# A change to a kernel

A Trainium2 kernel in raw Bass. Each change is traced through the code before it is run; then its result is given, and at the end why.

## The inputs

From the reference program:

~~~python
D_MODEL = 1024
BATCH = 1
SEQ = 256
DEPTH = 2
CHUNK = 64
MIX_WIDTH = D_MODEL
RWKV_HEADS = 8
RWKV_HEAD_DIM = 64
RWKV_WIDTH = RWKV_HEADS * RWKV_HEAD_DIM
DECAY_LORA = 64
ICL_LORA = 64
GATE_LORA = 128
RWKV_IN = 3 * RWKV_WIDTH + DECAY_LORA + ICL_LORA + GATE_LORA
RET_HEADS = 4
RET_QK_DIM = 64
RET_V_DIM = 128
RET_QK_WIDTH = RET_HEADS * RET_QK_DIM
RET_V_WIDTH = RET_HEADS * RET_V_DIM
RET_IN = 2 * RET_QK_WIDTH + 2 * RET_V_WIDTH
PROJ_WIDTH = RWKV_IN + RET_IN
D_FF = 2816
ROPE_BASE = 10000.0
NORM_EPS = 1e-6
LN_X_EPS = 64e-5
HEAD_DIM = 64
A_Q_HEADS = 8
A_KV_HEADS = 2
A_GROUP = A_Q_HEADS // A_KV_HEADS
WINDOW = 128
BLOCK = 128
ROPE_THETA = 500000.0
ROPE_DIM = HEAD_DIM // 4
A_WIDTH = A_Q_HEADS * HEAD_DIM
KV_WIDTH = A_KV_HEADS * HEAD_DIM
B_GROUPS = 8
B_GROUP_DIM = 64
B_WIDTH = B_GROUPS * B_GROUP_DIM
CHUNK_2 = 128
EVEN_IN_WIDTH = A_WIDTH + 2 * KV_WIDTH + 2 * B_WIDTH
EVEN_MIX_WIDTH = A_WIDTH + B_WIDTH
POOL_WINDOWS = (2, 4, 8, 16)
MEM_LEN = 256
def setup_inputs(seed=0):
    out = dict(first_inputs(seed))
    for name, value in second_inputs(seed + 1).items():
        if name != "x":
            out[name + "_2"] = value
    return out
def setup_inputs(seed=0):
    import zlib
    import numpy as np
    out = dict(_drawn_inputs(seed))
    spreads = {}
    factors = {'ln_x_b': 2.745,
     'l0_sinks_2': 8.0,
     'l0_sgu_ln_g_2': 2.97,
     'l0_sgu_ln_b_2': 8.0,
     'l1_ln3_b_2': 2.861}
    for name, (base, spread) in spreads.items():
        noise = np.random.default_rng([zlib.crc32(name.encode()), seed]).standard_normal(out[name].shape)
        drawn = base * np.exp(spread * noise) if base else spread * noise
        out[name] = __import__('jax').numpy.asarray(drawn.astype(out[name].dtype))
    for name, factor in factors.items():
        out[name] = (out[name] * factor).astype(out[name].dtype)
    return out
~~~

## The kernel

This version passes the check below. Parts that the changes do not touch are left out, as marked.

~~~python
from contextlib import ExitStack
import numpy as np
import concourse.bass as bass
from concourse import mybir
F32 = mybir.dt.float32
F32R = mybir.dt.float32r
BF16 = mybir.dt.bfloat16
I32 = mybir.dt.int32
ALU = mybir.AluOpType
ACT = mybir.ActivationFunctionType
AX = mybir.AxisListType
ds = bass.ds
P = 128
D = 1024
S = 256
NT = S // P
KB = D // P
DEPTH = 2
# ... lines 19 to 40 left out
T_POOL = T2 + T2_SMALL
T_ALL = T_POOL + 4 * NT * S
ALPHA = (2.0 * DEPTH) ** 0.25
W0 = 448
# ... lines 45 to 51 left out
def tables():
    t = np.zeros((P, T_ALL), np.float64)
# ... lines 54 to 84 left out
    for g, win in enumerate(POOLS):
        for n in range(NT):
            js = np.arange(P)[:, None] + n * P
            c0 = T_POOL + (g * NT + n) * S
# ... lines 89 to 91 left out
CR = 2
def both_blocks(nc, A, out):
    ctx = ExitStack()
    with ctx:
        def sb(name, shape, dt=F32):
            return ctx.enter_context(nc.sbuf_tensor(name, shape, dt))
        def sem(name):
            return ctx.enter_context(nc.semaphore(name))
# ... lines 100 to 103 left out
        xTh = sb("xTh", [P, KB, S], F32R)
        xTl = sb("xTl", [P, KB, S], F32R)
# ... lines 106 to 121 left out
        proj = sb("proj", [P, NT, PROJ])
        par = sb("par", [P, 5, RW])
        RA = sb("RA", [P, 5376])
# ... lines 125 to 160 left out
        pool_t = h2[:, 2048:4096].rearrange("p (g t n) -> p g t n", g=4, t=NT)
# ... lines 162 to 186 left out
        memT = tlf[:, 0:2048].rearrange("p (k s) -> p k s", k=KB)
        kT = tlf[:, 2048:4096].rearrange("p (k s) -> p k s", k=KB)
        vM = RA[:, 0:2048].rearrange("p (t n) -> p t n", t=NT)
# ... lines 190 to 197 left out
        sgw = RB[:, 4608:5632].rearrange("p (g n) -> p g n", g=SG)
        sgT = gt[:].rearrange("p t n -> p (t n)").rearrange("p (g n) -> p g n", g=SG)
        px = RB[:, 0:2048].rearrange("p (a n) -> p a n", a=2 * XH)
        pxT = RB[:, 2048:4096].rearrange("p (h m s) -> p h m s", h=XH, m=NT)
        mapT = xn[:].rearrange("p t n -> p (t n)").rearrange("p (k s) -> p k s", k=KB)
        tab_in = sem("tab_in")
        gain_in = [sem(f"gain_in{n}") for n in range(2)]
        norm_done = sem("norm_done")
        rs_asked = sem("rs_asked")
        rs_given = sem("rs_given")
        xn_ready = sem("xn_ready")
        xT_psum = sem("xT_psum")
# ... lines 210 to 215 stand in the diff
        used = [sem(f"{m}_used") for m in ("gate", "up", "down")]
        silu_ready = sem("silu_ready")
        h_ready = sem("h_ready")
        hT_ready = sem("hT_ready")
        chunk_in = [sem(f"chunk_in{n}") for n in range(4)]
        chunk_hi = sem("chunk_hi")
        chunk_lo = sem("chunk_lo")
        chunk_used = sem("chunk_used")
        group_done = sem("group_done")
        group_out = sem("group_out")
        vec = sem("vec")
        setup = sem("setup")
# ... lines 228 to 273 left out
        pool_in = sem("pool_in")
# ... lines 275 to 303 left out
        acc_free = sem("acc_free")
# ... lines 305 to 318 left out
        def _(sp):
            sp.dma_start(tab[:], A["tables"][:, 0:T_RES]).then_inc(tab_in, 16)
            sp.dma_start(x[:], A["x"][0].rearrange("(t p) d -> p t d", p=P)).then_inc(tab_in, 16)
            def chunk_load(q, n4, src):
                hold(sp, chunk_used, 4 * n4 + q % 4 + 1)
                sp.dma_start(chunk_raw(q, src.shape[1], src.shape[2]), src).then_inc(chunk_in[q % 4], 16)
            def step_load(m, turn, j, src):
                hold(sp, lo_done[m], 2 * turn + j + 1)
# ... lines 327 to 329 left out
                sp.dma_start(dst, src).then_inc(raw_in[m][j], 16)
            def ffn_load(wg, wu, wd, l, t0):
                with sp.Fori(0, TURNS_FFN) as g:
# ... lines 333 to 337 left out
            def steps_split(steps):
                for m in range(2):
                    hold(sp, lo_done[m], steps + CR)
            def chunks_multiplied(chunks):
                hold(sp, chunk_used, chunks + 4)
            with sp.Fori(0, DEPTH) as l:
                hold(sp, norm_done, 3 * l + 1)
                sp.dma_start(gain[:, 0], A["ffn1_norm"][l].partition_broadcast(P)).then_inc(gain_in[0], 16)
                sp.dma_start(gain[:, 1], A["mix_norm"][l].partition_broadcast(P)).then_inc(gain_in[1], 16)
                w_in = A["w_in"][l].rearrange("(k p) n -> p k n", p=P)
                ffn_load(A["ffn1_w_gate"], A["ffn1_w_up"], A["ffn1_w_down"], l, 2 * TURNS_FFN * l)
                steps_split(2 * STEPS_FFN * l + STEPS_FFN)
                for c in range(4):
                    chunk_load(c, 10 * l, w_in[:, 2 * c:2 * c + 2, 0:GW])
                hold(sp, norm_done, 3 * l + 2)
                sp.dma_start(gain[:, 0], A["ffn2_norm"][l].partition_broadcast(P)).then_inc(gain_in[0], 16)
                sp.dma_start(mu, A["shift_mu"][l].partition_broadcast(P)).then_inc(param_in, 16)
                for n, name in enumerate(("w0", "a0", "k_k", "k_a")):
                    sp.dma_start(par[:, n], A[name][l].partition_broadcast(P)).then_inc(param_in, 16)
                sp.dma_start(par[:, 4], A["r_k"][l].rearrange("h n -> (h n)").partition_broadcast(P)).then_inc(param_in, 16)
                sp.dma_start(WL[0:64], A["w_lora_up"][l]).then_inc(param_in, 16)
                sp.dma_start(WL[64:128], A["a_lora_up"][l]).then_inc(param_in, 16)
                sp.dma_start(GL, A["g_lora_up"][l]).then_inc(param_in, 16)
                sp.dma_start(dist, A["tables"][:, T_DIST:T2].rearrange("p (h n) -> p h n", h=RETH)).then_inc(param_in, 16)
                with sp.Fori(1, 8) as g:
                    for c in range(4):
                        chunk_load(c, 10 * l + g, w_in[:, 2 * c:2 * c + 2, ds(g * GW, GW)])
                hold(sp, group_out, 10 * l + 8 + CR)
                sp.wait_ge(zero_row, l + 1)
                sp.dma_start(prev[1:P], proj[0:P - 1, :, 0:RWKV_IN]).then_inc(shift_in, 16)
                sp.dma_start(prev[0:1, 1], proj[P - 1:P, 0, 0:RWKV_IN]).then_inc(shift_in, 16)
                w_out = A["w_out"][l].rearrange("(k p) n -> p k n", p=P)
                for c in range(4):
                    chunk_load(c, 10 * l + 8, w_out[:, 2 * c:2 * c + 2, 0:512])
                hold(sp, tilde, l + 1)
                sp.dma_start(par[:, 0], A["ln_x_w"][l].partition_broadcast(P)).then_inc(ln_in, 16)
                sp.dma_start(par[:, 1], A["ln_x_b"][l].partition_broadcast(P)).then_inc(ln_in, 16)
# ... lines 375 to 377 left out
                ffn_load(A["ffn2_w_gate"], A["ffn2_w_up"], A["ffn2_w_down"], l, 2 * TURNS_FFN * l + TURNS_FFN)
            hold(sp, norm_done, 3 * DEPTH + 1)
            sp.dma_start(gain[:, 0], A["final_norm"].partition_broadcast(P)).then_inc(gain_in[0], 16)
            def by_row(w):
                return w.rearrange("(k p) n -> p k n", p=P)
            q = 40 * DEPTH
            def load2(w, c0, width):
                nonlocal q
                for c in range(4):
                    chunk_load(q, q // 4, by_row(w)[:, 2 * c:2 * c + 2, c0:c0 + width])
                    q += 1
            for dst, src in (
                (pf[:, 0:T2_SMALL], A["tables"][:, T2:T2 + T2_SMALL]),
                (sinks, A["l0_sinks_2"].partition_broadcast(P)),
                (rbias, A["router_bias_2"].partition_broadcast(P)),
                (pscale, A["l1_pool_scale_2"].rearrange("(k p) -> p k", p=P)),
                (sgb, A["l0_sgu_b_2"].rearrange("g t -> t g")),
                (rw, by_row(A["router_w_2"])),
                (sgu_g, A["l0_sgu_ln_g_2"].partition_broadcast(P)),
                (sgu_bb, A["l0_sgu_ln_b_2"].partition_broadcast(P)),
                (pos_i, A["positions_2"][0].rearrange("(t p) -> p t", p=P)),
                (sgw, A["l0_sgu_w_2"].rearrange("g t s -> t g s")),
                (mem, A["mem_2"][0].rearrange("(t p) d -> p t d", p=P)),
            ):
                sp.dma_start(dst, src, allow_slow_non_contiguous=True).then_inc(par2_in, 16)
# ... lines 403 to 415 stand in the diff
                for name in ("w_out", "xq", "xo"):
                    for j in range(2):
                        load2(w[name], j * 512, 512)
                chunks_multiplied(q)
                t0 = 4 * TURNS_FFN + NE * TURNS_E * l
                with sp.Fori(0, NE) as e:
                    for tt in range(TURNS_E):
                        for j in range(2):
                            turn = t0 + TURNS_E * e + tt
                            cols = slice((2 * tt + j) * P, (2 * tt + j + 1) * P)
                            step_load(0, turn, j, w["e_gate"][e].rearrange("(k p) f -> p k f", p=P)[:, :, cols])
                            step_load(1, turn, j, w["e_up"][e].rearrange("(k p) f -> p k f", p=P)[:, :, cols])
                            step_load(2, turn, j, w["e_down"][e, cols, :])
            sp.wait_ge(norm_done, 3 * DEPTH + 8)
            sp.dma_start(out[0].rearrange("(t p) d -> p t d", p=P), x[:]).then_inc(out_done, 16)
            sp.wait_ge(out_done, 16)
        @block.gpsimd
        def _(pool):
# ... lines 434 to 437 left out
            with pool.Fori(0, DEPTH) as l:
# ... lines 439 to 457 left out
            with pool.Fori(6 * DEPTH, 6 * DEPTH + 8) as n:
                rsqrt(n)
        @block.scalar
        def _(act):
            def turn_rows(r, dst):
                for b in (0, 2):
                    act.wait_ge(xT_psum, 4 * r + b + 1)
                    nc.scalar.activation(dst[:, 2 * b:2 * b + 2, :], PS[:, 4 + b, :], ACT.Copy).then_inc(xT_act, 2)
            def turn_split(r):
                for b in range(4):
                    act.wait_ge(xT_psum, 4 * r + b + 1)
                    nc.scalar.activation(xTh[:, 2 * b:2 * b + 2, :].rearrange("p k s -> p (k s)"), PS[:, 4 + b, :], ACT.Copy).then_inc(xT_act, 1)
            def split(m, turn, j):
                act.wait_ge(raw_in[m][j], 16 * turn + 16)
                act.wait_ge(used[m], 2 * turn + j + 1)
                nc.scalar.activation(whi[:, m], raw[:, m, j], ACT.Copy).then_inc(hi_done[m], 1)
# ... lines 474 to 476 left out
            def split_chunk(n4, c, width):
                act.wait_ge(chunk_in[c], 16 * n4 + 16)
                act.wait_ge(chunk_used, 4 * n4 + c + 3)
                nc.scalar.activation(whi[:, c % 2, 0:2 * width], raw[:, c // 2, c % 2, 0:2 * width], ACT.Copy).then_inc(chunk_hi, 1)
# ... lines 481 to 506 left out
            with act.Fori(0, DEPTH) as l:
# ... lines 508 to 515 left out
                def evac_in(g, j):
                    act.wait_ge(group_done, 10 * l + g + 1 + CR)
                    nc.scalar.activation(proj[:, :, ds(g * GW, GW)], PS[:, 2 * j:2 * j + 2, 0:GW], ACT.Copy).then_inc(group_out, 1)
# ... lines 519 to 528 left out
                act.wait_ge(group_out, 10 * l + 8 + CR)
                nc.scalar.activation(proj[:, :, GCOL:PROJ], proj[:, :, GCOL:PROJ], ACT.Silu).then_inc(ret_g, 1)
                act.wait_ge(qkT_psum, l + 1)
                nc.scalar.activation(qkT.rearrange("p q t n -> p (q t n)"), PS[:, 4:6, :].rearrange("p b n -> p (b n)"),
                                     ACT.Copy).then_inc(qkT_ready, 1)
                act.wait_ge(ret_o, l + 1)
                nc.scalar.activation(xn[:, :, RW:2 * RW], PS[:, 0:2, :], ACT.Copy).then_inc(ret_oc, 1)
# ... lines 536 to 539 left out
                nc.scalar.activation(lT.rearrange("p b s -> p (b s)"), PS[:, 4, :], ACT.Copy).then_inc(lT_ready, 1)
                act.wait_ge(lora_out, l + 1)
                nc.scalar.activation(gt[:], PS[:, 6:8, :], ACT.Copy).then_inc(g_ready, 1)
# ... lines 543 to 551 left out
                for t in range(NT):
                    act.wait_ge(tr_psum, 2 * l + t + 1)
                    nc.scalar.activation(ART.rearrange("p q n -> p (q n)"), PS[:, 0:2, :].rearrange("p b n -> p (b n)"),
                                         ACT.Copy).then_inc(tr_act, 1)
                    act.wait_ge(av_psum, 2 * l + t + 1)
                    nc.scalar.activation(AV, PS[:, 0, :], ACT.Copy).then_inc(av_ready, 1)
                    for lev in range(1, 6):
                        for hf in range(2):
# ... lines 560 to 562 left out
                            nc.scalar.activation(QM[:, 4 * hf:4 * hf + 4, :].rearrange("p h n -> p (h n)"), PS[:, 2 + hf, :],
                                                 ACT.Copy).then_inc(q_ready, 1)
                    act.wait_ge(gT_psum, 2 * l + t + 1)
                    nc.scalar.activation(tl[:, 3, t], PS[:, 1, :], ACT.Copy).then_inc(gT_ready, 1)
                    for hf in range(2):
                        rows = slice(64 * hf, 64 * hf + 64)
                        act.wait_ge(u_psum, 4 * l + 2 * t + hf + 1)
                        nc.scalar.activation(U[rows], PS[rows, 2, :], ACT.Copy).then_inc(u_ready, 1)
                    act.wait_ge(y_psum, 2 * l + t + 1)
                    nc.scalar.activation(xn[:, t, 0:RW], PS[:, 1, :], ACT.Copy).then_inc(y_ready, 1)
# ... lines 573 to 580 left out
            def gains(k, g, b):
                act.wait_ge(norm_done, 3 * DEPTH + k + 2)
                act.dma_start(gain[:, 0], g.partition_broadcast(P)).then_inc(gain_in[0], 16)
                act.dma_start(gain[:, 1], b.partition_broadcast(P)).then_inc(gain_in[1], 16)
            def evac(n, dst):
                act.wait_ge(group_done, n + 1 + CR)
                b = 2 * (n % 2)
                nc.scalar.activation(dst, PS[:, b:b + 2, 0:dst.shape[2]] if len(dst.shape) == 3 else PS[:, b:b + 2, :], ACT.Copy)\
                    .then_inc(group_out, 1)
            def evac_turned(n, dst, j):
                act.wait_ge(group_done, n + 1 + CR)
                b = 2 * (n % 2)
                nc.scalar.activation(dst[:, 4 * j:4 * j + 4, :].rearrange("p k s -> p (k s)"), PS[:, b:b + 2, :].rearrange("p b n -> p (b n)"),
                                     ACT.Copy).then_inc(group_out, 1)
            q = 40 * DEPTH
            def split_chunks(count, width=512):
                nonlocal q
                for _ in range(count):
                    split_chunk(q // 4, q % 4, width)
                    q += 1
            split_chunks(2, W0)
            turn_split(8)
            turn_rows(9, memT)
            act.wait_ge(par2_in, 176)
            nc.scalar.activation(rwh[:], rw, ACT.Copy).then_inc(rw_split, 1)
            for l in range(DEPTH):
                gains(3 * l, A[f"l{l}_ln1_g_2"], A[f"l{l}_ln1_b_2"])
                n = 20 + 14 * l
                r = 10 if l == 0 else 15
                if l == 0:
                    for j in range(4):
                        split_chunks(4 if j < 3 else 2, W0)
                        evac(n + j, hid[:, :, j * W0:(j + 1) * W0])
                    n += 4
                    act.wait_ge(ang_ready, 1)
                    nc.scalar.activation(red, red, ACT.Sin).then_inc(sin_ready, 1)
# ... lines 617 to 637 stand in the diff
                    for half in range(2):
                        act.wait_ge(pT_psum, half + 1)
                        nc.scalar.activation(pTw[:, 4 * half:4 * half + 4].rearrange("p h b n -> p (h b n)"),
                                             PS[:, 3 * half:3 * half + 3, :].rearrange("p b n -> p (b n)"), ACT.Copy).then_inc(pT_ready, 1)
                    act.wait_ge(pv_psum, 1)
                    nc.scalar.activation(xn[:, :, 0:512], PS[:, 6:8, :], ACT.Copy).then_inc(pv_ready, 1)
                    split_chunks(2)
                    turn_split(r)
                    split_chunks(6)
                else:
                    split_chunks(2, S)
                    turn_split(r)
                    split_chunks(2, S)
                    split_chunks(8)
# ... lines 652 to 654 left out
                split_chunks(2)
                turn_split(r)
                gains(3 * l + 1, A[f"l{l}_ln2_g_2"], A[f"l{l}_ln2_b_2"])
                for j in range(2):
                    split_chunks(4 if j == 0 else 2)
                    evac_turned(n + j, qT, j)
                act.wait_ge(xe_asked, l + 1)
                nc.scalar.activation(px, px, ACT.Exp, scale=1.0 / 16).then_inc(xe_ready, 1)
                act.wait_ge(xpT_psum, l + 1)
                nc.scalar.activation(pxT.rearrange("p h m s -> p (h m s)"), PS[:, 0:4, :].rearrange("p b n -> p (b n)"), ACT.Copy)\
                    .then_inc(xpT_ready, 1)
                split_chunks(2)
                turn_split(r + 1)
                split_chunks(6)
                t0 = 4 * TURNS_FFN + NE * TURNS_E * l
                first_split(t0)
                turn_split(r + 2)
                gains(3 * l + 2, A[f"l{l}_ln3_g_2"], A[f"l{l}_ln3_b_2"])
                act.wait_ge(re_asked, l + 1)
                nc.scalar.activation(lg, lg, ACT.Exp).then_inc(re_ready, 1)
# ... lines 675 to 680 stand in the diff
            nc.vector.memset(zero[:], 0.0).then_inc(setup, 1)
            nc.vector.memset(rs_in[:], 1.0).then_inc(setup, 1)
            nc.vector.memset(neg_half[:], -0.5).then_inc(setup, 1)
            dve.wait_ge(setup, 3)
            dve.sem_inc(hT_ready, CR)
            dve.sem_inc(norm_done, 1)
            for m in range(3):
                dve.sem_inc(lo_done[m], CR)
            def rsqrt(n):
                dve.wait_ge(rs_given, n + 1)
            def rms(own, n, g, g_value, ask, dst=xn):
                for t in range(NT):
                    own(nc.vector.tensor_tensor_reduce(xn[:, t], x[:, t], x[:, t], 1.0, 0.0, ALU.mult, ALU.add, rs_in[:, t:t + 1]))
                nc.vector.tensor_scalar(rs_in[:, 0:2], rs_in[:, 0:2], 1.0 / D, 1e-6, ALU.mult, ALU.add).then_inc(rs_asked, 1)
                rsqrt(ask)
# ... lines 696 to 706 left out
            def turn_split(r):
                for b in range(4):
                    dve.wait_ge(xT_act, 4 * r + b + 1)
                    f = slice(2 * b, 2 * b + 2)
                    nc.vector.tensor_tensor(xTl[:, f, :].rearrange("p k s -> p (k s)"), PS[:, 4 + b, :],
                                            xTh[:, f, :].rearrange("p k s -> p (k s)").bitcast(F32), ALU.subtract).then_inc(xT_dve, 1)
# ... lines 713 to 717 left out
            def split_chunk(ns, c, width):
                dve.wait_ge(chunk_hi, 4 * ns + c + 1)
                nc.vector.tensor_tensor(wlo[:, c % 2, 0:2 * width], raw[:, c // 2, c % 2, 0:2 * width],
                                        whi[:, c % 2, 0:2 * width].bitcast(F32), ALU.subtract).then_inc(chunk_lo, 1)
            def split(m, turn, j):
                dve.wait_ge(hi_done[m], 2 * turn + j + 1)
                nc.vector.tensor_tensor(wlo[:, m], raw[:, m, j], whi[:, m].bitcast(F32), ALU.subtract).then_inc(lo_done[m], 1)
            def step(turn, j, more=True, between=None):
# ... lines 726 to 734 left out
                nc.vector.tensor_tensor(hTl[:, j], h32[:, j], hTh[:, j].bitcast(F32), ALU.subtract).then_inc(hT_ready, 1)
# ... lines 736 to 753 left out
            with dve.Fori(0, DEPTH) as l:
# ... lines 755 to 769 left out
                dve.wait_ge(group_out, 10 * l + 8 + CR)
# ... lines 771 to 779 left out
                own(TTop(qk[:, :, :, 0:32], qk[:, :, :, 0:32], ta, ALU.subtract))
# ... lines 781 to 790 left out
                own(TTop(prev, prev, pr, ALU.subtract))
# ... lines 792 to 891 left out
                    split_chunk(10 * l + 8, c, 512)
                turn_split(4 * l + 2)
                for j in range(2):
                    for c in range(4 * j + 2, 6 if j == 0 else 8):
                        split_chunk(10 * l + 8 + c // 4, c % 4, 512)
                    dve.wait_ge(group_done, 10 * l + 8 + j + 1 + CR)
                    xs = x[:, :, j * 512:(j + 1) * 512]
                    TTop(xs, xs, PS[:, 2 * j:2 * j + 2, :], ALU.add).then_inc(group_out, 1)
                dve.wait_ge(group_out, 10 * l + 10 + CR)
                rms(own, 3 * l + 2, 0, 32 * l + 32, 6 * l + 5)
                turn_for_steps(4 * l + 3, 2 * TURNS_FFN * l + TURNS_FFN)
                ffn(own, 2 * TURNS_FFN * l + TURNS_FFN)
# ... lines 904 to 918 stand in the diff
                    last = nc.vector.scalar_tensor_tensor(out=x[:, t], in0=x[:, t], scalar=rs_out[:, t:t + 1], in1=gain[:, 1], op0=ALU.mult, op1=ALU.add)
                last.then_inc(norm_done, 1)
                dve.wait_ge(norm_done, 3 * DEPTH + k + 3)
            q = 40 * DEPTH
            def split_chunks(count, width=512):
                nonlocal q
                for _ in range(count):
                    split_chunk(q // 4, q % 4, width)
                    q += 1
            def turn_for_group(r, width=512):
                dve.sem_inc(xn_ready, 1)
                split_chunks(2, width)
                turn_split(r)
            def residual(n):
                for j in range(2):
                    split_chunks(4 if j == 0 else 2)
                    dve.wait_ge(group_done, n + j + 1 + CR)
                    xs = x[:, :, j * 512:(j + 1) * 512]
                    nc.vector.scalar_tensor_tensor(out=xs, in0=xs, scalar=ALPHA, in1=PS[:, 2 * j:2 * j + 2, :], op0=ALU.mult, op1=ALU.add)\
                        .then_inc(group_out, 1)
                dve.wait_ge(group_out, n + 2 + CR)
# ... lines 940 to 943 left out
            def window_attention():
                for j in range(4):
                    split_chunks(4 if j < 3 else 2, W0)
                dve.wait_ge(par2_in, 176)
                dve.wait_ge(rw_split, 1)
                nc.vector.tensor_tensor(rwl[:], rw, rwh[:].bitcast(F32), ALU.subtract).then_inc(rw_split, 1)
# ... lines 950 to 965 left out
                dve.wait_ge(group_out, 24 + CR)
# ... lines 967 to 977 left out
                own(TTop(x1, ra, rb, ALU.subtract))
# ... lines 979 to 992 left out
                rsqrt(6 * DEPTH + 1)
# ... lines 994 to 1005 left out
                TTop(SA, SA, bc(mrow[:, 0:8], P), ALU.subtract)
                TTop(SB, SB, bc(mrow[:, 8:16], 256), ALU.subtract)
                TTop(pair(srow), row(sinks), pair(mrow), ALU.subtract).then_inc(ex_asked, 1)
# ... lines 1009 to 1025 left out
            def memory_attention(l):
# ... lines 1027 to 1029 left out
                TTop(px, ps, bc(mrow[:, 0:8], 256), ALU.subtract).then_inc(xe_asked, 1)
# ... lines 1031 to 1047 left out
            def experts(l):
                dve.wait_ge(rt_psum, l + 1)
                own(nc.vector.tensor_reduce(mrow[:, 0:2], pair(PS[:, 0, 0:32]), AX.X, ALU.max))
                own(TTop(pair(lg), pair(PS[:, 0, 0:32]), bc(mrow[:, 0:2], NE), ALU.subtract))
                dve.sem_inc(acc_free, 1)
# ... lines 1053 to 1072 left out
                def add(e):
                    dve.wait_ge(used[2], 2 * (t0 + TURNS_E * e + TURNS_E) + 1)
                    dve.wait_ge(acc_free, 17 * l + 1 + e)
                    for t in range(NT):
                        last = nc.vector.scalar_tensor_tensor(out=x[:, t], in0=acc[:, t * D:(t + 1) * D], scalar=comb[:, ds(t * NE + e, 1)],
                                                              in1=x[:, t], op0=ALU.mult, op1=ALU.add)
                    last.then_inc(acc_free, 1)
                with dve.Fori(0, NE - 1) as e:
                    t = t0 + TURNS_E * e
                    step(t, 1)
                    step(t + 1, 0)
                    step(t + 1, 1)
                    step(t + 2, 0, between=lambda: add(e))
                t = t0 + TURNS_E * (NE - 1)
# ... lines 1087 to 1092 stand in the diff
            turn_rows(9, memT)
            for l in range(DEPTH):
                n = 28 if l == 0 else 42
                r = 10 if l == 0 else 16
                if l == 0:
                    window_attention()
                    turn_for_group(10)
                    residual(n)
                    r = 11
                else:
                    split_chunks(6)
                    turn_for_group(15, S)
                    split_chunks(2, S)
                    for j in range(2):
                        dve.wait_ge(group_done, 40 + j + 1 + CR)
                        bs = slice(4 * j, 4 * j + 4)
                        src = PS[:, 2 * j:2 * j + 2, :].rearrange("p b (k s) -> p (b k) s", k=2)
                        TTop(mapT[:, bs], src, bc(pscale[:, bs], S), ALU.mult)
                        own(TTop(xTh[:, bs], src, bc(pscale[:, bs], S), ALU.mult))
                        TTop(xTl[:, bs], mapT[:, bs], xTh[:, bs].bitcast(F32), ALU.subtract).then_inc(group_out, 1)
                        split_chunks(1)
                    residual(n)
                    r = 16
                layer_norm(3 * l, 6 * DEPTH + 2 + 3 * l)
                turn_for_group(r)
                split_chunks(6)
                memory_attention(l)
                turn_for_group(r + 1)
                residual(n + 4)
# ... lines 1122 to 1129 stand in the diff
            mm = nc.tensor.matmul
            pe.wait_ge(tab_in, 32)
            pe.wait_ge(setup, 3)
            for m in range(3):
                pe.sem_inc(used[m], 1)
            pe.sem_inc(chunk_used, 4)
            pe.sem_inc(group_done, CR)
            pe.sem_inc(group_out, CR)
            def turn_rows(r, src=xn):
                pe.wait_ge(xn_ready, r + 1)
                for b in range(4):
                    for n in range(4):
# ... lines 1142 to 1147 left out
            def gate_up(turn, j):
                for m in range(2):
                    pe.wait_ge(lo_done[m], 2 * turn + j + 1 + CR)
                    if m == 0:
                        pe.wait_ge(hT_ready, 2 * turn + j + 1)
                    for k in range(KB):
                        out_, ks = PS[:, 4 + j, m * S:(m + 1) * S], slice(k * P, (k + 1) * P)
                        mm(out_, whi[:, m, ks], xTh[:, k, :], start=(k == 0), stop=False)
                        mm(out_, whi[:, m, ks], xTl[:, k, :], start=False, stop=False)
                        last = mm(out_, wlo[:, m, ks], xTh[:, k, :], start=False, stop=(k == KB - 1))
                    last.then_inc(used[m], 1)
            def down(turn, j, opens=None):
                pe.wait_ge(lo_done[2], 2 * turn + j + 1 + CR)
                pe.wait_ge(hT_ready, 2 * turn + j + 1 + CR)
                if opens is not None:
                    pe.wait_ge(acc_free, opens)
# ... lines 1164 to 1199 left out
            def group(n, n4, ns, slot, width):
                pe.wait_ge(group_out, n + 1)
                for c in range(4):
                    pe.wait_ge(chunk_lo, 4 * ns + c + 1)
                    for t in range(NT):
                        for i in range(2):
                            out_, k, ts, ws = PS[:, 2 * slot + t, 0:width], 2 * c + i, slice(t * P, (t + 1) * P), slice(i * width, (i + 1) * width)
                            mm(out_, xTh[:, k, ts], whi[:, c % 2, ws], start=(k == 0), stop=False)
                            mm(out_, xTh[:, k, ts], wlo[:, c % 2, ws], start=False, stop=False)
                            last = mm(out_, xTl[:, k, ts], whi[:, c % 2, ws], start=False, stop=(k == KB - 1))
                    last.then_inc(chunk_used, 1)
                group_end(n4)
            with pe.Fori(0, DEPTH) as l:
# ... lines 1213 to 1227 left out
                pe.wait_ge(group_out, 10 * l + 8 + CR)
# ... lines 1229 to 1364 left out
            n4 = 10 * DEPTH
            ns = 10 * DEPTH
            def group2(n, width):
                nonlocal n4, ns
                group(n, n4, ns, n % 2, width)
                n4, ns = n4 + 1, ns + 1
            def memory_values(n):
                nonlocal n4
                slot = n % 2
                pe.wait_ge(group_out, n + 1)
                for c in range(4):
                    pe.wait_ge(chunk_in[c], 16 * n4 + 16)
                    w = chunk_raw(c, 2, 512)
                    for t in range(NT):
                        for i in range(2):
                            last = mm(PS[:, 2 * slot + t, :], memT[:, 2 * c + i, t * P:(t + 1) * P], w[:, i, :],
                                      start=(c == 0 and i == 0), stop=(c == 3 and i == 1))
                    last.then_inc(chunk_used, 1)
                group_end(n4)
                n4 += 1
            def group_turned(n, split):
                nonlocal n4, ns
                slot = n % 2
                pe.wait_ge(group_out, n + 1)
                for c in range(4):
                    if split:
                        pe.wait_ge(chunk_lo, 4 * ns + c + 1)
                    else:
                        pe.wait_ge(chunk_in[c], 16 * n4 + 16)
                    w = chunk_raw(c, 2, 512)
                    for f in range(4):
                        out_ = PS[:, 2 * slot + f // 2, (f % 2) * S:(f % 2 + 1) * S]
                        for i in range(2):
                            k, ws = 2 * c + i, slice(i * 512 + f * P, i * 512 + (f + 1) * P)
                            opens, closes = k == 0 and f % 2 == 0, k == KB - 1
                            if split:
                                mm(out_, whi[:, c % 2, ws], xTh[:, k, :], start=opens, stop=False, skip_group_check=True)
                                mm(out_, whi[:, c % 2, ws], xTl[:, k, :], start=False, stop=False, skip_group_check=True)
                                last = mm(out_, wlo[:, c % 2, ws], xTh[:, k, :], start=False, stop=closes, skip_group_check=True)
                            else:
                                last = mm(out_, w[:, i, f * P:(f + 1) * P], memT[:, k, :], start=opens, stop=closes, skip_group_check=True)
                    last.then_inc(chunk_used, 1)
                group_end(n4)
                n4 += 1
                ns += split
            turn_rows(8, x)
# ... lines 1411 to 1423 stand in the diff
                            i = 2 * q + t
                            nc.tensor.transpose(PS[:, 4 + i // 4, (i % 4) * P:(i % 4 + 1) * P], hid[:, t, q * P:(q + 1) * P], ident)
                    for g in range(2):
                        for t in range(NT):
                            i = 2 * g + t
                            last = nc.tensor.transpose(PS[:, 6, i * P:(i + 1) * P], kdup[:, t, g].rearrange("p c n -> p (c n)"), ident)
                    last.then_inc(swT_psum, 1)
                    pe.wait_ge(swT_ready, 1)
                    for h in range(QH):
                        b, q, g = 64 * (h % 2), h // 2, h // 4
                        if h >= 4:
                            pe.wait_ge(sc_read, h - 3)
                        mm(PS[:, 4 + h % 4, 0:P], qT2[b:b + 64, q, 0], kT2[b:b + 64, g, 0], start=True, stop=True)
                        mm(PS[:, 4 + h % 4, P:SW], qT2[b:b + 64, q, 1], kT2[b:b + 64, g].rearrange("p t n -> p (t n)"), start=True, stop=True)\
                            .then_inc(sc_psum, 1)
                    pe.wait_ge(sc_read, QH)
# ... lines 1440 to 1449 stand in the diff
                    for g in range(SG):
                        last = mm(PS[:, 6 + g // 4, (g % 4) * P:(g % 4 + 1) * P], sgT[:, g], vg[:, :, g * 64:(g + 1) * 64], start=True, stop=True)
                    last.then_inc(sgu_psum, 1)
                    pe.wait_ge(p_ready, 1)
                    pe.wait_ge(group_out, n + CR)
                    for half in range(2):
                        for i in range(12):
                            h, b3 = 4 * half + i // 3, i % 3
                            last = nc.tensor.transpose(PS[:, 3 * half + i // 4, (i % 4) * P:(i % 4 + 1) * P], Sc[:, h, b3 * P:(b3 + 1) * P], ident)
                        last.then_inc(pT_psum, 1)
                    pe.wait_ge(pT_ready, 2)
                    pe.wait_ge(gate_read, 1)
                    for h in range(QH):
                        ks = slice(640 + 64 * (h // 4), 704 + 64 * (h // 4))
                        os_ = slice(h * HD, (h + 1) * HD)
                        mm(PS[:, 6, os_], pTw[:, h, 0], hid[:, 0, ks], start=True, stop=True)
                        mm(PS[:, 7, os_], pTw[:, h, 1], hid[:, 0, ks], start=True, stop=False)
                        last = mm(PS[:, 7, os_], pTw[:, h, 2], hid[:, 1, ks], start=False, stop=True)
                    last.then_inc(pv_psum, 1)
                    turn_rows(10)
# ... lines 1470 to 1475 stand in the diff
                                      start=(t == 0), stop=(t == NT - 1))
                        if k % 2:
                            last.then_inc(xT_psum, 1)
                    turned(15)
                    for j in range(2):
                        pe.wait_ge(group_out, n + 1)
                        for g in range(2):
                            pe.wait_ge(chunk_lo, 4 * ns + 2 * j + g + 1)
                            for d in range(2):
                                for c in range(2):
                                    out_, k, ws = PS[:, 2 * j + g, d * S:(d + 1) * S], 2 * (2 * j + g) + c, slice(c * S + d * P, c * S + (d + 1) * P)
                                    mm(out_, whi[:, g, ws], xTh[:, k, :], start=(c == 0), stop=False)
                                    mm(out_, whi[:, g, ws], xTl[:, k, :], start=False, stop=False)
                                    last = mm(out_, wlo[:, g, ws], xTh[:, k, :], start=False, stop=(c == 1))
# ... lines 1490 to 1494 left out
                    pe.wait_ge(group_out, n + CR)
                    r = 16
                for j in range(2):
                    group2(n + j, 512)
                n += 2
                turn_rows(r, x)
                for j in range(2):
                    group_turned(n + j, True)
                n += 2
                pe.wait_ge(group_out, n + CR)
                for h in range(XH):
                    for t in range(NT):
                        for d in range(2):
                            last = mm(PS[:, 4 + h, t * S:(t + 1) * S], qT[:, 2 * h + d, t * P:(t + 1) * P], kT[:, 2 * h + d, :],
# ... lines 1509 to 1517 left out
                for h in range(XH):
                    for d in range(2):
                        for m in range(NT):
                            last = mm(PS[:, 4 + h, d * S:(d + 1) * S], vM[:, m, (2 * h + d) * P:(2 * h + d + 1) * P], pxT[:, h, m, :],
                                      start=(m == 0), stop=(m == NT - 1))
                    last.then_inc(xT_psum, 1)
                turned(r + 1)
                for j in range(2):
                    group2(n + j, 512)
                turn_rows(r + 2, x)
                pe.wait_ge(rw_split, 2)
                for t in range(NT):
                    for k in range(KB):
                        out_, ts = PS[:, 0, t * NE:(t + 1) * NE], slice(t * P, (t + 1) * P)
                        mm(out_, xTh[:, k, ts], rwh[:, k, :], start=(k == 0), stop=False)
                        mm(out_, xTh[:, k, ts], rwl[:, k, :], start=False, stop=False)
                        last = mm(out_, xTl[:, k, ts], rwh[:, k, :], start=False, stop=(k == KB - 1))
# ... lines 1535 to 1540 stand in the diff
        "ffn2_w_up", "ffn2_w_down", "final_norm", "mem_2", "positions_2", "router_w_2", "router_bias_2",
        "l0_w_in_2", "l0_sinks_2", "l0_sgu_ln_g_2", "l0_sgu_ln_b_2", "l0_sgu_w_2", "l0_sgu_b_2", "l0_w_out_2",
        "l0_ln1_g_2", "l0_ln1_b_2", "l0_xq_2", "l0_xkv_2", "l0_xo_2", "l0_ln2_g_2", "l0_ln2_b_2", "l0_e_gate_2",
        "l0_e_up_2", "l0_e_down_2", "l0_ln3_g_2", "l0_ln3_b_2", "l1_w_in_2", "l1_pool_w_2", "l1_pool_scale_2",
        "l1_w_out_2", "l1_ln1_g_2", "l1_ln1_b_2", "l1_xq_2", "l1_xkv_2", "l1_xo_2", "l1_ln2_g_2", "l1_ln2_b_2",
        "l1_e_gate_2", "l1_e_up_2", "l1_e_down_2", "l1_ln3_g_2", "l1_ln3_b_2"]
def kernel(**inputs):
    import concourse.bacc as bacc
    from concourse.bass_utils import run_bass_kernel_spmd as run
    nc = bacc.Bacc("TRN2", target_bir_lowering=False, num_devices=1)
    arrays, args = {}, {}
    for name in _INS + ["tables"]:
        a = tables() if name == "tables" else np.ascontiguousarray(inputs[name])
# ... lines 1554 to 1559 left out
~~~

## The check

Each version is built for the chip and then run in the instruction-level simulator with its race detector on. The run must end, and the outputs must be finite and agree with the reference within bounds. A version can fail by a data race, a semaphore race, a deadlock, NaN or inf, wrong values, a read of memory that it has not written, or a refusal by the build. The simulator fills memory that was never written with NaN and refuses most reads of bytes that still belong to an earlier tile.

## Change 1, to the kernel above

~~~diff
--- before.py
+++ after.py
@@ -210,6 +210,7 @@
         xT_act = sem("xT_act")
         xT_dve = sem("xT_dve")
         rw_split = sem("rw_split")
+        mem_split = sem("mem_split")
         raw_in = [[sem(f"{m}_in{n}") for n in range(2)] for m in ("gate", "up", "down")]
         hi_done = [sem(f"{m}_hi") for m in ("gate", "up", "down")]
         lo_done = [sem(f"{m}_lo") for m in ("gate", "up", "down")]
@@ -403,13 +404,15 @@
             for l in range(DEPTH):
                 w = {n: A[f"l{l}_{n}_2"] for n in ("w_in", "w_out", "xq", "xkv", "xo", "e_gate", "e_up", "e_down")}
                 steps_split(4 * STEPS_FFN + 2 * NE * TURNS_E * l)
-                for j in range(4 if l == 0 else 2):
-                    load2(w["w_in"], j * (W0 if l == 0 else 512), W0 if l == 0 else 512)
-                if l:
-                    sp.dma_start(pool_t.rearrange("p g t n -> p (g t n)"), A["tables"][:, T_POOL:T_ALL]).then_inc(pool_in, 16)
+                if l == 0:
+                    for j in range(4):
+                        load2(w["w_in"], j * W0, W0)
                 for j in range(4):
                     load2(w["xkv"], j * 512, 512)
                 if l == 1:
+                    for j in range(2):
+                        load2(w["w_in"], j * 512, 512)
+                    sp.dma_start(pool_t.rearrange("p g t n -> p (g t n)"), A["tables"][:, T_POOL:T_ALL]).then_inc(pool_in, 16)
                     for g in range(4):
                         chunk_load(q, q // 4, A["l1_pool_w_2"][g].rearrange("(c p) d -> p c d", p=P))
                         q += 1
@@ -617,21 +620,21 @@
                     act.wait_ge(group_out, n + CR)
                     nc.scalar.activation(hid[:, :, 768:1792], hid[:, :, 768:1792], ACT.Gelu_apprx_tanh).then_inc(gelu_ready, 1)
                 else:
+                    n += 4
                     for j in range(2):
                         split_chunks(4 if j == 0 else 2)
                         evac(n + j, hid1[:, :, j * 512:(j + 1) * 512])
                     n += 2
-                q += 16
-                for j in range(2):
-                    evac_turned(n + j, kT, j)
                 if l == 0:
+                    q += 16
+                    for j in range(2):
+                        evac_turned(n + j, kT, j)
                     act.wait_ge(swT_psum, 1)
                     nc.scalar.activation(qT2.rearrange("p q t n -> p (q t n)"), PS[:, 4:6, :].rearrange("p b n -> p (b n)"), ACT.Copy)
                     nc.scalar.activation(kT2.rearrange("p g t n -> p (g t n)"), PS[:, 6, :], ACT.Copy).then_inc(swT_ready, 1)
-                for j in range(2):
-                    evac(n + 2 + j, vM[:, :, j * 512:(j + 1) * 512])
-                n += 4
-                if l == 0:
+                    for j in range(2):
+                        evac(n + 2 + j, vM[:, :, j * 512:(j + 1) * 512])
+                    n += 4
                     act.wait_ge(ex_asked, 1)
                     nc.scalar.activation(Sc, Sc, ACT.Exp)
                     nc.scalar.activation(srow, srow, ACT.Exp).then_inc(ex_ready, 1)
@@ -675,6 +678,13 @@
                 experts(t0)
                 if l == 0:
                     split_chunks(2)
+                    nc.scalar.activation(xTh[:].rearrange("p k s -> p (k s)"), memT.rearrange("p k s -> p (k s)"), ACT.Copy).then_inc(mem_split, 1)
+                    for j in range(2):
+                        split_chunks(4)
+                        evac_turned(34 + j, kT, j)
+                    for j in range(2):
+                        split_chunks(4)
+                        evac(36 + j, vM[:, :, j * 512:(j + 1) * 512])
                     turn_split(14)
         @block.vector
         def _(dve):
@@ -904,15 +914,17 @@
                 assert own.n == VEC_LAYER, own.n
             own = chain(dve, vec, DEPTH * VEC_LAYER)
             rms(own, 3 * DEPTH, 0, 32 * DEPTH + 16, 6 * DEPTH, x)
-            def layer_norm(k, ask):
+            def layer_norm(k, ask, chunks=False):
                 for t in range(NT):
                     for c in range(2):
                         own(nc.vector.bn_stats(stats[:, c], x[:, t, c * 512:(c + 1) * 512]))
                     own(nc.vector.bn_aggr(aggr[:, t], stats))
+                    split_chunks(chunks)
                 nc.vector.tensor_scalar(rs_in[:, 0:2], aggr[:, :, 1], 1e-5, None, ALU.add).then_inc(rs_asked, 1)
                 dve.wait_ge(gain_in[0], 16 * (2 * DEPTH + 2 + k))
                 for t in range(NT):
                     own(nc.vector.scalar_tensor_tensor(out=x[:, t], in0=x[:, t], scalar=aggr[:, t, 0:1], in1=gain[:, 0], op0=ALU.subtract, op1=ALU.mult))
+                    split_chunks(chunks)
                 rsqrt(ask)
                 dve.wait_ge(gain_in[1], 16 * (DEPTH + 1 + k))
                 for t in range(NT):
@@ -1087,6 +1099,11 @@
                 step(t, 1)
                 step(t + 1, 0)
                 step(t + 1, 1, False)
+                if l == 0:
+                    split_chunks(2)
+                    dve.wait_ge(mem_split, 1)
+                    nc.vector.tensor_tensor(xTl[:].rearrange("p k s -> p (k s)"), memT.rearrange("p k s -> p (k s)"),
+                                            xTh[:].rearrange("p k s -> p (k s)").bitcast(F32), ALU.subtract).then_inc(mem_split, 1)
                 add(NE - 1)
                 dve.wait_ge(acc_free, 17 * (l + 1))
             turn_for_group(8, W0)
@@ -1122,8 +1139,9 @@
                 layer_norm(3 * l + 1, 6 * DEPTH + 3 + 3 * l)
                 turn_for_steps(r + 2, 4 * TURNS_FFN + NE * TURNS_E * l)
                 experts(l)
-                layer_norm(3 * l + 2, 6 * DEPTH + 4 + 3 * l)
+                layer_norm(3 * l + 2, 6 * DEPTH + 4 + 3 * l, l == 0)
                 if l == 0:
+                    split_chunks(10)
                     turn_for_group(14)
         @block.tensor
         def _(pe):
@@ -1411,13 +1429,13 @@
             pe.wait_ge(par2_in, 176)
             turn_rows(9, mem)
             for l in range(DEPTH):
-                n = 20 + 14 * l
+                n = 20 if l == 0 else 38
                 for j in range(4 if l == 0 else 2):
                     group2(n + j, W0 if l == 0 else 512)
                 n += 4 if l == 0 else 2
-                for j in range(2):
-                    group_turned(n + j, False)
                 if l == 0:
+                    for j in range(2):
+                        group_turned(n + j, False)
                     pe.wait_ge(rope_ready, 2)
                     for q in range(4):
                         for t in range(NT):
@@ -1440,10 +1458,9 @@
                     for g in range(SG):
                         last = nc.tensor.transpose(PS[:, 4 + g // 4, (g % 4) * P:(g % 4 + 1) * P], sgw[:, g], ident)
                     last.then_inc(sgT_psum, 1)
-                for j in range(2):
-                    memory_values(n + 2 + j)
-                n += 4
-                if l == 0:
+                    for j in range(2):
+                        memory_values(n + 2 + j)
+                    n += 4
                     pe.wait_ge(sgT_ready, 1)
                     pe.wait_ge(vg_ready, 1)
                     vg = hid[:, :, 1280:1792]
@@ -1470,6 +1487,7 @@
                     r = 11
                 else:
                     pe.wait_ge(pool_in, 16)
+                    pe.wait_ge(group_out, n + CR)
                     for k in range(KB):
                         for t in range(NT):
                             last = mm(PS[:, 4 + k // 2, (k % 2) * S:(k % 2 + 1) * S], hid1[:, t, k * P:(k + 1) * P], pool_t[:, k // 2, t],
@@ -1535,6 +1553,12 @@
                 last.then_inc(rt_psum, 1)
                 experts(4 * TURNS_FFN + NE * TURNS_E * l, 17 * l + 1)
                 if l == 0:
+                    pe.wait_ge(mem_split, 2)
+                    pe.wait_ge(acc_free, 17)
+                    for j in range(2):
+                        group_turned(34 + j, True)
+                    for j in range(2):
+                        group2(36 + j, 512)
                     turn_rows(14, x)
 _INS = ["x", "ffn1_norm", "ffn1_w_gate", "ffn1_w_up", "ffn1_w_down", "mix_norm", "w_in", "shift_mu", "w0", "w_lora_up",
         "a0", "a_lora_up", "g_lora_up", "k_k", "k_a", "r_k", "ln_x_w", "ln_x_b", "w_out", "ffn2_norm", "ffn2_w_gate",
~~~

### Trace

1. The diff, hunk by hunk.
 - Semaphore `mem_split` is added.
 - SP: layer 1 loads `xkv` before `w_in`, and `pool_t` (`h2[:, 2048:4096]`) after `w_in`.
 - ACT, layer bodies: layer 1 loses the `kT`/`vM` evacuations and the `q += 16`, and gains `n += 4`.
 - ACT, after layer 0's experts: `memT` is copied to `xTh`, then 16 splits and evacuations 34..37.
 - DVE `layer_norm`: optional `split_chunks(chunks)`, four calls in all.
 - DVE `experts`: two chunk splits and a write of `xTl` before `add(NE - 1)`.
 - DVE, end of layer 0: `split_chunks(10)`.
 - PE: layer 1 starts at n = 38; `group_turned(n + j, False)` and `memory_values` stay in layer 0 only; a `group_out` wait precedes the pool products; groups 34..37 follow layer 0's experts, in banks 0-3.

2. SP's chunk numbers. Layer 0 loads 4 + 4 + 6 = 14 groups, numbers 20..33, ending at q = 136. Layer 1 now loads xkv as 34..37, w_in as 38, 39, pool_w as 40, then w_out from 41. PE starts with n4 = 20, reaches 34, and uses 34..37 for memory and 38, 39 for w_in. The update of n4 after the pool products is left out, but its value on entry is still 40. The orders agree.

3. ACT's q. Layer 0: 80, 16 splits to 96, `q += 16` to 112, then 24 splits to 136. After experts come 2 + 4·4 = 18 splits: 16 of xkv and two of w_in. Layer 1 adds 4 + 2, completing the eight w_in chunks at q = 160. The next `split_chunks(2, S)` reads group 40. Dropping `q += 16` is matched by 16 real splits.

4. DVE's q skips unsplit chunks: 80 + 16 + 24 = 120, so ns = 30. PE's ns is 20 + 4 + 6 = 30, since `ns += split` adds 0 for False and `memory_values` adds none. Group 34 waits `chunk_lo` at 121..124. DVE splits 2 in `experts`, 4 in `layer_norm` and 10 after it: 16. `turn_for_group(14)` adds 2 and layer 1 adds 6. Other calls pass `chunks=False`, so `range(False)` is empty; `range(True)` gives one trip. `split_chunks` is defined later than `layer_norm`, but before its first call. All counts agree.

5. Group numbers and slots. ACT evacuates 34, 35 into `kT` and 36, 37 into `vM`, from banks `2 * (n % 2)`, the same slots PE uses. Layer 1 on ACT: 20 + 14 + 4 = 38, then 38, 39, n = 40. PE: 38, 39, n = 40. DVE waits `40 + j + 1 + CR` and uses n = 42 for the residual. These match.

6. Can ACT overwrite `xTh` while the last gate/up still reads it? The experts helper on ACT is left out. The printed copy comes after a split into `whi[:, 1]`, whose `chunk_used` wait is 4·34 + 1 + 3 = 140, already met by the initial 4 plus 136 chunks. That wait gives no order with the last expert step. However, the version before wrote the same `whi[:, 1]` at the same place under the race detector and passed, so a left-out wait must cover the last m = 1 products. Those products raise only `used[1]`, on their final matmul, which also reads `xTh`. An order covering the weight reads therefore covers the `xTh` reads. The skill's TensorE page states that MATMULs complete in program order, so router and m = 0 reads are earlier still.

7. DVE's `xTl` write follows `dve.wait_ge(mem_split, 1)`, which inherits that order. Its `wlo[:, 0]` and `wlo[:, 1]` writes wait for `chunk_hi`, raised after ACT's protected `whi` writes. DVE's increment takes `mem_split` to 2 only after the wait for 1, so no other increment can meet either wait. PE waits for 2, covering both operands.

8. Is `memT` whole and alive at the copy? ACT and DVE wrote it in `turn_rows(9, memT)`. The earlier version still read it by matmul in layer 1, later than this point, so experts do not destroy it. ACT has since waited on DVE's `xe_asked` and `re_asked`, later in DVE's program, so DVE's halves are ordered. The rearranged operands both have 2048 fp32 per partition; `xTh` is F32R and read by `bitcast(F32)` as in `turn_split`.

9. Banks 0-3 hold `acc`. DVE does `sem_inc(acc_free, 1)` and sixteen `add`s, for 17. PE waits `acc_free` 17 before group 34, so DVE's last read is complete. Group 34 waits `group_out` 35; CR + 34 = 36 is present. Group 36 waits 37, reached by evacuation 34; group 37 waits 38, by evacuation 35. `turn_rows(14, x)` uses banks 4-7 as before.

10. Deadlock search. DVE splits chunks 0, 1 before `add(15)`. ACT needs their loads; SP needs only the last `lo_done`, which DVE has produced. ACT's copy needs no PE group. DVE then writes `xTl`, adds, and PE starts. ACT splits 2..5 need uses through chunk 3, all in group 34, then evacuates 34. Splits 6..9 need chunk 7; 10..13 need chunk 11; 14..17 need chunk 15. Group 37 needs evacuation 35, already behind ACT. DVE supplies low parts 2..5 inside the norm and 6..15 after it. Its `gain_in` data was requested by `gains(2, ...)` before experts, and rsqrt is served by the pool. No cycle appears.

11. `xn_ready` is raised only after all 16 splits. PE needs 15 of it only after group 37. ACT's `turn_split(14)` overwrites `xTh` after `xT_psum` from transposes behind those groups in PE order; DVE's `xTl` write follows `xT_act`.

12. Do `kT` and `vM` now written early collide with `hid1` or `pool_t`? The bases of `hid1` and `acc` are left out. Formerly `hid1` was written before `kT`, and `vM`'s last evacuation was unordered with the pool products reading `hid1` and `pool_t`. An overlap would have been wrong or a race, so the regions are disjoint. Users of RA or `tlf` inside the experts stage end before `acc_free` 17 as far as printed.

13. `hid1` before the pool products: the removed memory groups used to supply this order. The new `pe.wait_ge(group_out, n + CR)` with n = 40 waits for 42, the count after evacuation 39. `pool_t` is covered by `pool_in` 16. SP reaches that DMA once w_in 39 is issuable, needing only group 38, so the wait is satisfiable.

14. Values. `group_turned(..., True)` clears each bank once, at k = 0 with f even; the odd f finds clear bits and overwrites, as the Trainium skill's PSUM page describes. The three products high·high, high·low, low·high replace an fp32 product by the split used for other projections. `group2` contracts k = 2c + i against token columns, as `memory_values` did. Scale and layout are preserved.

15. Limits. One semaphore is added against the 256 on the core, of which some are reserved; the total cannot be formed from the printed lines. No SBUF is added. The operands of ACT's new copy of `memT` and of DVE's new subtract are all in SBUF.

16. Weighing: no counter, slot or operand disagrees. The riskiest new access is ACT's overwrite of `xTh`, ordered by the same left-out protection that `whi[:, 1]` needs, with `pe.wait_ge(mem_split, 2)` closing its reader side. The early reuse of banks 0-3 is closed by `pe.wait_ge(acc_free, 17)`. The forecast is a pass, with residual risk in hidden aliases.

Verdict before the run: it passes the check (chance of passing: 86 in 100).

### Result

The version passed the check.

## Why change 1 passed

A near version failed with a data race:

~~~text
RaceCondition: Single-core race (core 0)
READ(proj) without proper synchronization with prior op WRITE(proj) which is Activation instruction #954, but this READ is only synchronized with Activation instructions through #953.
Prior Instruction I-2251 : ACT Activation wait:S[group_done]>=42 out=[dt.float32@proj_set+512:[[6656, 128], [1024, 2], [1, 512]]] in=[dt.float32@PS_set+1024:[[4096, 128], [1, 1024]], 0, 1, 0] func=ActivationFunctionType.Copy  update:S[group_out]++1
[cut]
~~~

From that version to this one:

~~~diff
--- before.py
+++ after.py
@@ -1488,4 +1488,5 @@
                 else:
                     pe.wait_ge(pool_in, 16)
+                    pe.wait_ge(group_out, n + CR)
                     for k in range(KB):
                         for t in range(NT):
~~~

The weakest place is layer 1's read of `hid1` by the pool products. Before the change, PE ran memory groups 36..39 between w_in groups 34, 35 and those products. Group 37 began with `pe.wait_ge(group_out, n + 1)` for 38, which is CR = 2 plus evacuations 0..35, so both halves of `hid1` were written.

The change moves the memory groups to the end of layer 0 and numbers w_in 38, 39. Group 39 waits only for 40, and its `chunk_lo` waits reach ACT through the last chunk split, which stands just before `evac(39, ...)`. That split is likely #953.

The message names the missing step. ACT #954 waits `S[group_done]>=42`, which is 39 + 1 + 2, and reads PSUM at element 1024, bank 2. It writes 512 columns of two rows of 1024 in `proj`, the second half of `hid1`. The near version differs only by `pe.wait_ge(group_out, n + CR)`. With n = 40 it waits for 42, the count after that evacuation. The deciding rule is from the message and the code: a reader on another engine must be synchronized with the writer's engine through the writer itself, here ACT #954, not only through the instruction before it.

The other new reuses hold as well: `pe.wait_ge(acc_free, 17)` frees banks 0-3, and `mem_split` 2 covers both parts of memT.

The trace in hindsight. The forecast was right. Step 13 decided it: it saw that the removed memory groups had ordered `hid1`, and that the new wait for 42 replaces them; the near run confirms exactly that. The recount agrees for `chunk_lo` 121..124, `chunk_used` 140, 18 ACT splits, 16 DVE splits before `turn_for_group(14)`, and `acc_free` 17. Step 6 rested on a left-out wait inferred from the earlier version's write of `whi[:, 1]`, and step 12 inferred disjoint regions without the bases. The pass settles both for the simulator; on a chip they are not run.

To carry over. When work is moved away from between a producer's evacuation and its reader, list the waits that the moved work carried and check that the reader still waits for the count after the last evacuation, not only for the one that frees a bank.
